# A change to a kernel

A Trainium2 kernel in Tile for eight cores. Each change is traced through the code before it is run; then its result is given, and at the end why.

## The inputs

From the reference program:

~~~python
D_MODEL = 2048
BATCH = 1
SEQ = 512
DEPTH = 1
HEAD_DIM = 64
N_HEADS_TOTAL = D_MODEL // HEAD_DIM
N_HEADS_A = N_HEADS_TOTAL // 4
N_KV_A = N_HEADS_A // 4
N_HEADS_B = N_HEADS_TOTAL // 4
N_HEADS_C = N_HEADS_TOTAL // 2
BLOCK = 128
WINDOW_A = 128
DILATED_PAIRS = ((128, 1), (512, 4), (2048, 16))
N_BUCKETS = 32
T5_MAX_DIST = 2048
D_FF = 256 * (-(-(8 * D_MODEL // 3) // 256))
CONV_WIDTH = 3
EPS = 1e-6
NEG_INF = -1e30
A_Q = N_HEADS_A * HEAD_DIM
A_KV = N_KV_A * HEAD_DIM
B_W = N_HEADS_B * HEAD_DIM
C_W = N_HEADS_C * HEAD_DIM
IN_WIDTH = A_Q + 2 * A_KV + 3 * B_W + 3 * C_W
MIX_WIDTH = A_Q + B_W + C_W
kernel_name = "hymba_style_swa_stickbreak_dilated_convffn"
_drawn_inputs = setup_float32
def setup_float32(seed: int = 0) -> dict:
    key = jax.random.key(0)
    ks = jax.random.split(key, 20)
    f32 = jnp.float32
    def nrm(k, shape, scale):
        return jax.random.normal(k, shape, f32) * scale
    return {
        "x": nrm(ks[0], (BATCH, SEQ, D_MODEL), 1.0),
        "attn_norm": 1.0 + nrm(ks[1], (DEPTH, D_MODEL), 0.02),
        "w_in": nrm(ks[2], (DEPTH, D_MODEL, IN_WIDTH), D_MODEL ** -0.5),
        "a_q_gain": 1.0 + nrm(ks[3], (DEPTH, HEAD_DIM), 0.02),
        "a_k_gain": 1.0 + nrm(ks[4], (DEPTH, HEAD_DIM), 0.02),
        "a_sinks": nrm(ks[5], (DEPTH, N_HEADS_A), 0.5),
        "c_q_gain": 1.0 + nrm(ks[6], (DEPTH, HEAD_DIM), 0.02),
        "c_k_gain": 1.0 + nrm(ks[7], (DEPTH, HEAD_DIM), 0.02),
        "rel_bias_table": nrm(ks[8], (N_BUCKETS, N_HEADS_A + N_HEADS_C), 0.5),
        "mix_out_gain": 1.0 + nrm(ks[9], (DEPTH, MIX_WIDTH), 0.02),
        "w_out": nrm(ks[10], (DEPTH, MIX_WIDTH, D_MODEL), MIX_WIDTH ** -0.5),
        "ffn_norm": 1.0 + nrm(ks[11], (DEPTH, D_MODEL), 0.02),
        "w_up": nrm(ks[12], (DEPTH, D_MODEL, 2 * D_FF), D_MODEL ** -0.5),
        "conv_w": nrm(ks[13], (DEPTH, CONV_WIDTH, 2 * D_FF), CONV_WIDTH ** -0.5),
        "conv_b": nrm(ks[14], (DEPTH, 2 * D_FF), 0.02),
        "w_down": nrm(ks[15], (DEPTH, D_FF, D_MODEL), D_FF ** -0.5),
    }
def setup_float32(seed=0):
    import zlib
    import numpy as np
    out = dict(_drawn_inputs(seed))
    spreads = {}
    factors = {'a_q_gain': 6.564,
     'a_k_gain': 8.0,
     'a_sinks': 57.318,
     'c_q_gain': 5.033,
     'c_k_gain': 5.436,
     'mix_out_gain': 3.636,
     'ffn_norm': 5.068,
     'conv_b': 5.098}
    for name, (base, spread) in spreads.items():
        noise = np.random.default_rng([zlib.crc32(name.encode()), seed]).standard_normal(out[name].shape)
        drawn = base * np.exp(spread * noise) if base else spread * noise
        out[name] = __import__('jax').numpy.asarray(drawn.astype(out[name].dtype))
    for name, factor in factors.items():
        out[name] = (out[name] * factor).astype(out[name].dtype)
    return out
def setup_inputs():
    return {k: jnp.asarray(v).astype(jnp.bfloat16) for k, v in setup_float32(0).items()}
~~~

## The kernel

This version passes the check below.

~~~python
import math
import numpy as np
import ml_dtypes
import concourse.bass as bass
import concourse.tile as tile
from concourse import mybir
F32, BF, HF = mybir.dt.float32, mybir.dt.bfloat16, mybir.dt.float16
ACT = mybir.ActivationFunctionType
OP = mybir.AluOpType
GROUP = [list(range(8))]
EIGHT = ("core_a", "core_b", "hbm")
EPS = 1e-6
def input_shard_spec():
    return {
        "w_out": (None, None, EIGHT),
        "w_down": (None, None, EIGHT),
        "a_sinks": (None, EIGHT),
        "ffn_norm": (None, EIGHT),
    }
def _bucket(d):
    d = np.maximum(d, 0)
    large = 16 + (np.log(np.maximum(d, 1).astype(np.float32) / np.float32(16)) / np.float32(math.log(128.0))
                  * np.float32(16)).astype(np.int32)
    return np.where(d < 16, d, np.minimum(large, 31))
def _constants():
    p = np.arange(128)
    eye = np.eye(128)
    ind = np.zeros((128, 128))
    ind[:64, 0] = 1
    ind[64:, 1] = 1
    ind[:, 2] = 1
    c16 = np.concatenate([
        eye,
        (p[:, None] >= p[None, :]).astype(float),
        np.ones((128, 128)),
        (p[:, None] < p[None, :]).astype(float),
        np.where(p[:, None] >= p[None, :], 30000.0, 0),
        eye[::-1],
        (p[:, None] // 64 == p[None, :] // 64) / 64.0,
        ind,
    ], axis=1).astype(np.float16)
    d = 511 - np.arange(640)
    oh = ((_bucket(d)[None, :] == np.arange(32)[:, None]) & (d >= 0)[None, :]).astype(ml_dtypes.bfloat16)
    cnt = (d <= 128).astype(int) + (d % 4 == 0) + (d % 16 == 0)
    with np.errstate(divide="ignore"):
        lc = np.where((d >= 0) & (cnt > 0), np.log(np.maximum(cnt, 1)), -1e30)
    la = np.where((d >= 0) & (d <= 127), 0.0, -1e30)
    lm = np.stack([la, lc, lc]).astype(np.float32)
    return c16, oh, lm
def kernel(tc, ins, outs):
    nc = tc.nc
    out = outs[0]
    pid = nc.sync.partition_id()
    pidg = nc.gpsimd.partition_id()
    c16n, ohn, lmn = _constants()
    w_in, w_up = ins["w_in"][0], ins["w_up"][0]
    x = ins["x"][0]
    from contextlib import ExitStack
    with ExitStack() as top:
        pool = lambda **kw: top.enter_context(tc.tile_pool(**kw))
        cons = pool(name="cons", bufs=1)
        psum = top.enter_context(tc.psum_pool(name="psum", bufs=1))
        work = pool(name="work", bufs=3)
        def bank(tag, bufs):
            def get(shape, dt=F32):
                return psum.tile(shape, dt, name="p" + tag, tag=tag, bufs=bufs)
            return get
        pa, pb, pc, po = bank("a", 2), bank("b", 3), bank("c", 2), bank("o", 1)
        E = mybir.EngineType
        manual = lambda: tc.manual_schedule(engines={E.PE, E.Activation, E.DVE, E.Pool})
        def behind(ins, first, cls=mybir.DependencyClass.Sync):
            tc.add_manual_dep(ins.ins, first.ins.name, mybir.DependencyInfo(cls, mybir.DependencyReason.DATA),
                              reason="order")
        long = pool(name="long", bufs=1)
        attp = tc.tile_pool(name="att", bufs=1, side="right")
        att = attp.__enter__()
        p1 = tc.tile_pool(name="p1", bufs=1)
        p1c = p1.__enter__()
        dram = pool(name="dram", bufs=1, space=bass.MemoryType.DRAM)
        paced = []
        def load(**kw):
            paced.append(nc.sync.dma_start(**kw))
            if len(paced) > 4:
                behind(paced[-1], paced[-5])
            return paced[-1]
        z0 = long.tile([128, 12288], BF, name="z0", tag="z")
        xn = [z0[:, t * 2048:(t + 1) * 2048] for t in range(4)]
        xr = [a.bitcast(HF) for a in xn]
        for t in range(4):
            load(out=xn[t], in_=x[t * 128:(t + 1) * 128, :])
        wv = w_in.rearrange("(k p) c -> p k c", p=128)
        kv = pid // 4
        def load_in(name, *segs, step=16):
            w = p1c.tile([128, 16, sum(n for _, n in segs)], BF, name=name)
            dst = 0
            for src, n in segs:
                for k in range(0, 16, step):
                    load(out=w[:, k:k + step, dst:dst + n], in_=wv[:, k:k + step, bass.ds(src, n)])
                dst += n
            return w
        w_cq = load_in("w_cq", (2304 + pid * 128, 128), step=8)
        w_ck = load_in("w_ck", (3328 + pid * 128, 128), step=8)
        w_abq = load_in("w_abq", (pid * 64, 64), (768 + pid * 64, 64))
        w_abk = load_in("w_abk", (512 + kv * 64, 64), (1280 + pid * 64, 64))
        w_v = load_in("w_v", (4352 + pid * 128, 128), (640 + kv * 64, 64), (1792 + pid * 64, 64))
        wo = att.tile([128, 16, 256], BF, name="wo")
        w_out = ins["w_out"][0]
        load(out=wo[:, 0:8, :], in_=w_out[1024:2048, :].rearrange("(r p) c -> p r c", p=128))
        load(out=wo[0:64, 8:16, :], in_=w_out[0:512, :].rearrange("(r p) c -> p r c", p=64))
        load(out=wo[64:128, 8:16, :], in_=w_out[512:1024, :].rearrange("(r p) c -> p r c", p=64))
        xres = att.tile([128, 4, 256], BF, name="xres")
        load(out=xres[:], in_=x[:, bass.ds(pid * 256, 256)].rearrange("(t p) c -> p t c", p=128))
        wuv = w_up.rearrange("(k p) c -> p k c", p=128)
        def load_up(w, dst, src, n, step=4):
            return [load(out=w[:, k:k + step, dst:dst + n], in_=wuv[:, k:k + step, bass.ds(src + pid * 704, n)])
                    for k in range(0, 16, step)]
        wu1 = long.tile([128, 16, 640], BF, name="wu1")
        load_up(wu1, 0, 0, 384)
        load_up(wu1, 384, 5632, 256)
        wu2 = long.tile([128, 16, 768], BF, name="wu2", tag="z")
        load_up(wu2, 0, 384, 320)
        c16 = cons.tile([128, 1024], HF, name="c16")
        oh = cons.tile([32, 640], BF, name="oh")
        lm = cons.tile([3, 640], F32, name="lm")
        ident, tri, ones, strict, big, flip = (c16[:, i * 128:(i + 1) * 128] for i in range(6))
        an = cons.tile([16, 128], BF, name="an")
        tab = cons.tile([32, 3], BF, name="tab")
        sm = cons.tile([36, 128], BF, name="sm")
        sink = cons.tile([128, 1], BF, name="sink")
        sinkf = cons.tile([128, 1], F32, name="sinkf")
        cv = cons.tile([8, 768], BF, name="cv")
        cbf = cons.tile([128, 384], BF, name="cbf")
        c32 = cons.tile([128, 256], F32, name="c32")
        identb, blk, ind = cbf[:, 0:128], cbf[:, 128:256], cbf[:, 256:384]
        ident32, ones32 = c32[:, 0:128], c32[:, 128:256]
        epsc = cons.tile([128, 1], F32, name="epsc")
        mhalf = cons.tile([128, 12], F32, name="mhalf")
        gan = cons.tile([128, 16], F32, name="gan")
        strip = cons.tile([128, 3, 512], F32, name="strip")
        vec = cons.tile([3, 640], F32, name="vec")
        vecd = dram.tile([3, 640], F32, name="vecd")
        col = cons.tile([128, 36], F32, name="col")
        qg = cons.tile([128, 2], F32, name="qg")
        colv = cons.tile([128, 6, 8], F32, name="colv")
        mixv = cons.tile([128, 4], F32, name="mixv")
        xT = p1c.tile([128, 16, 512], HF, name="xT")
        qC = att.tile([128, 512], HF, name="qC")
        kC = [att.tile([128, 512], HF, name=f"kC{h}") for h in range(2)]
        qAB = att.tile([128, 512], HF, name="qAB")
        kA = att.tile([128, 512], HF, name="kA")
        kB = att.tile([128, 512], HF, name="kB")
        nkB = att.tile([128, 512], HF, name="nkB")
        v = att.tile([128, 4, 2, 256], HF, name="v")
        gCt = att.tile([128, 8, 260], F32, name="gC")
        gC = gCt[:].bitcast(BF)
        payCt = att.tile([128, 260], F32, name="payC")
        payC = payCt[:].bitcast(BF)
        payABt = att.tile([128, 264], F32, name="payAB")
        payAB = payABt[:].bitcast(BF)
        gABt = att.tile([128, 8, 264], F32, name="gAB")
        gAB = gABt[:].bitcast(BF)
        junk = gABt[:, 0:4, :].bitcast(BF).rearrange("p a b -> p (a b)")
        sqC = att.tile([128, 512], BF, name="sqC")
        sqAB = att.tile([128, 512], BF, name="sqAB")
        pay0 = long.tile([128, 512], BF, name="pay0")
        pay1t = long.tile([128, 260], F32, name="pay1")
        gX0 = long.tile([128, 8, 512], BF, name="gX0")
        gX1t = long.tile([128, 8, 260], F32, name="gX1")
        gX1 = gX1t[:].bitcast(BF)
        sp = [att.tile([128, 512], HF, name=f"sp{j}") for j in range(4)]
        aB = [att.tile([128, 512], HF, name=f"aB{j}") for j in range(4)]
        with manual():
            nc.scalar.dma_start(out=c16[:], in_=nc.inline_tensor(c16n, "c16t")[:, :])
            nc.scalar.preload_act_table_set("natural_log_exp_and_others")
            nc.scalar.dma_start(out=oh[:], in_=nc.inline_tensor(ohn, "oht")[:, :])
            nc.scalar.dma_start(out=lm[:], in_=nc.inline_tensor(lmn, "lmt")[:, :])
            nc.vector.memset(sm[:], 0.0)
            nc.vector.memset(epsc[:], EPS)
            nc.vector.memset(mhalf[:], -0.5)
            nc.gpsimd.dma_start(out=an[:], in_=ins["attn_norm"][0].rearrange("(k p) -> k p", p=128))
            rb_t = ins["rel_bias_table"]
            with nc.allow_non_contiguous_dma("three columns"):
                nc.gpsimd.dma_start(out=tab[:, 0:1], in_=rb_t[:, bass.ds(pidg, 1)])
                nc.gpsimd.dma_start(out=tab[:, 1:3], in_=rb_t[:, bass.ds(8 + pidg * 2, 2)])
            for row, nm in ((32, "c_q_gain"), (33, "c_k_gain"), (34, "a_q_gain"), (35, "a_k_gain")):
                nc.gpsimd.dma_start(out=sm[row:row + 1, 0:64], in_=ins[nm][0:1, :])
            nc.gpsimd.tensor_copy(cbf[:, 0:128], ident)
            nc.gpsimd.tensor_copy(cbf[:, 128:384], c16[:, 768:1024])
            nc.gpsimd.dma_start(out=sm[0:2, :], in_=ins["ffn_norm"][0].rearrange("(k p) -> k p", p=128))
            def row_norm(t):
                ss = work.tile([128, 2], F32, name="ss", tag="w0", bufs=12)
                nc.scalar.activation(junk[:, 0:1280], xn[t][:, 0:1280], ACT.Square, accum_out=ss[:, 0:1])
                nc.vector.tensor_tensor_reduce(junk[:, 1280:2048], xn[t][:, 1280:2048], xn[t][:, 1280:2048], 1.0, 0.0,
                                               OP.mult, OP.add, ss[:, 1:2])
                rx = work.tile([128, 1], F32, name="rx", tag="w0", bufs=12)
                nc.vector.tensor_scalar(rx[:], ss[:, 0:1], ss[:, 1:2], 1.0 / 2048, OP.add, OP.mult)
                nc.scalar.activation(rx[:], rx[:], ACT.Ln, bias=epsc[:])
                nc.scalar.activation(rx[:], rx[:], ACT.Exp, scale=-0.5)
                nc.vector.tensor_scalar(xr[t], xn[t], rx[:], None, OP.mult)
            def turn_x(hh, kq):
                ts = slice(hh * 256, hh * 256 + 256)
                ps = (pa if kq % 8 else pc)([128, 4, 256], HF)
                for k in range(4):
                    for t in range(2):
                        nc.tensor.transpose(ps[:, k, t * 128:(t + 1) * 128],
                                            xr[2 * hh + t][:, (kq + k) * 128:(kq + k + 1) * 128], ident)
                if kq % 8:
                    nc.vector.tensor_tensor(xT[:, kq:kq + 4, ts], ps[:],
                                            gan[:, kq:kq + 4].unsqueeze(2).broadcast_to([128, 4, 256]), OP.mult)
                else:
                    for k in range(4):
                        nc.scalar.activation(xT[:, kq + k, ts], ps[:, k, :], ACT.Copy, scale=gan[:, kq + k:kq + k + 1])
            row_norm(0)
            ps = pb([128, 16], BF)
            nc.tensor.transpose(ps[:], an[:], identb[0:16, 0:16])
            nc.vector.tensor_copy(gan[:], ps[:])
            row_norm(1)
            row_norm(2)
            for a, b in ((0, 512), (512, 640)):
                ps = pb([3, b - a])
                nc.tensor.matmul(ps[:], lhsT=tab[:], rhs=oh[:, a:b], start=True, stop=True)
                nc.vector.tensor_tensor(vec[:, a:b], ps[:], lm[:, a:b], OP.add)
            nc.gpsimd.dma_start(out=vecd[:], in_=vec[:])
            nc.gpsimd.memset(kC[0][64:128], 0.0)
            nc.gpsimd.memset(kC[1][0:64], 0.0)
            mg = ins["mix_out_gain"]
            nc.gpsimd.dma_start(out=sm[2:3, :], in_=mg[0:1, bass.ds(1024 + pidg * 128, 128)])
            for h in range(2):
                nc.gpsimd.dma_start(out=sm[3:4, 64 * h:64 * h + 64], in_=mg[0:1, bass.ds(512 * h + pidg * 64, 64)])
            nc.gpsimd.tensor_copy(sm[32:36, 64:128], sm[32:36, 0:64])
            base = vecd[:]
            skew = bass.AP(tensor=base.tensor, offset=base.offset, ap=[[1, 128], [640, 3], [1, 512]])
            nc.gpsimd.dma_start(out=strip[:], in_=skew)
            nc.gpsimd.dma_start(out=sink[:], in_=ins["a_sinks"][0:1, 0:1].broadcast_to([128, 1]))
            nc.gpsimd.dma_start(out=cv[0:6, 0:704],
                                in_=ins["conv_w"][0].rearrange("i (h c) -> (i h) c", h=2)[:, bass.ds(pidg * 704, 704)])
            nc.gpsimd.dma_start(out=cv[6:8, 0:704],
                                in_=ins["conv_b"].rearrange("o (h c) -> (o h) c", h=2)[:, bass.ds(pidg * 704, 704)])
            nc.gpsimd.memset(kA[64:128], 0.0)
            nc.gpsimd.memset(kB[0:64], 0.0)
            nc.gpsimd.memset(nkB[0:64], 0.0)
            nc.gpsimd.memset(v[:, :, :, 64:192], 0.0)
            nc.gpsimd.tensor_copy(c32[:, 0:128], ident)
            nc.gpsimd.tensor_copy(c32[:, 128:256], ones)
            nc.gpsimd.tensor_copy(sinkf[:], sink[:])
            nc.gpsimd.tensor_copy(cv[:, 704:768], cv[:, 640:704])
            row_norm(3)
            for hh in range(2):
                for kq in range(0, 16, 4):
                    turn_x(hh, kq)
            class Proj:
                def __init__(self, w):
                    self.w, self.k = w, 0
                    self.ps = pa([128, 512])
                def run(self, n):
                    for k in range(self.k, self.k + n):
                        nc.tensor.matmul(self.ps[:], lhsT=self.w[:, k, :], rhs=xT[:, k, :], start=(k == 0), stop=(k == 15))
                    self.k += n
            def norm_sq(ps, rows):
                sq = work.tile([128, 512], BF, name="sq", tag="w1", bufs=12)
                nc.scalar.activation(sq[0:rows], ps[0:rows], ACT.Square)
                return sq
            def norm_out(dst, ps, sq, gain, rows, rev):
                ms = pb([128, 512])
                nc.tensor.matmul(ms[0:rows], lhsT=blk[0:rows, 0:rows], rhs=sq[0:rows], start=True, stop=True)
                rs = work.tile([128, 512], F32, name="rs", tag="w2", bufs=5)
                nc.scalar.activation(rs[0:rows], ms[0:rows], ACT.Ln, bias=epsc[0:rows])
                nc.scalar.activation(rs[0:rows], rs[0:rows], ACT.Exp, scale=-0.5)
                for d, a, b in dst:
                    f = (lambda t: t.rearrange("p (i q) -> p i q", i=4)) if rev else (lambda t: t)
                    o = f(d)[:, :, ::-1] if rev else d
                    nc.vector.scalar_tensor_tensor(o, f(ps[a:b]), gain[a:b], f(rs[a:b]), OP.mult, OP.mult)
            class Soft:
                def __init__(self, q, k, strip_h, i, lo, sinks):
                    self.n = n = (i + 1 - lo) * 128
                    self.lo, self.i, self.sinks = lo, i, sinks
                    s = pb([128, n])
                    nc.tensor.matmul(s[:], lhsT=q[:, i * 128:(i + 1) * 128], rhs=k[:, lo * 128:(i + 1) * 128],
                                     start=True, stop=True)
                    neg = work.tile([128, 512], F32, name="neg", tag="w2", bufs=5)
                    st = self.st = work.tile([128, 4], F32, name="st", tag="w0", bufs=12)
                    nc.vector.tensor_tensor_reduce(neg[:, 0:n], s[:], strip_h[:, 512 - n:512], 1.0, -3e38, OP.add, OP.max, st[:, 0:1])
                    if sinks:
                        nc.vector.tensor_scalar(st[:, 1:2], st[:, 0:1], sinkf[:], -1.0, OP.max, OP.mult)
                    else:
                        nc.vector.tensor_scalar(st[:, 1:2], st[:, 0:1], -1.0, None, OP.mult)
                    p = self.p = work.tile([128, 512], HF, name="p", tag="w1", bufs=12)
                    nc.scalar.activation(p[:, 0:n], neg[:, 0:n], ACT.Exp, bias=st[:, 1:2], accum_out=st[:, 2:3])
                    if sinks:
                        nc.scalar.activation(st[:, 3:4], sinkf[:], ACT.Exp, bias=st[:, 1:2])
                def turn(self):
                    st, p, n = self.st, self.p, self.n
                    if self.sinks:
                        nc.vector.tensor_tensor(st[:, 2:3], st[:, 2:3], st[:, 3:4], OP.add)
                    ri = work.tile([128, 1], F32, name="ri", tag="w0", bufs=12)
                    nc.vector.reciprocal(ri[:], st[:, 2:3])
                    fr = work.tile([128, 128], HF, name="fr", tag="w1", bufs=12)
                    nc.vector.tensor_scalar(fr[:], flip, ri[:], None, OP.mult)
                    self.ps = pc([128, n])
                    for j in range(n // 128):
                        nc.tensor.matmul(self.ps[:, j * 128:(j + 1) * 128], lhsT=p[:, j * 128:(j + 1) * 128], rhs=fr[:],
                                         start=True, stop=True)
                def keep(self, act):
                    self.pt = att.tile([128, self.n], HF, name="pt", tag=f"pt{self.n}", bufs=4)
                    if act:
                        nc.scalar.activation(self.pt[:], self.ps[:], ACT.Copy)
                    else:
                        nc.vector.tensor_copy(self.pt[:], self.ps[:])
            class Values:
                def __init__(self, c0, g, t):
                    self.g, self.t = g, t
                    self.ps = pa([128, 128])
                    for k in range(16):
                        nc.tensor.matmul(self.ps[:], lhsT=xT[:, k, t * 128:(t + 1) * 128], rhs=w_v[:, k, c0:c0 + 128],
                                         start=(k == 0), stop=(k == 15))
                def keep(self):
                    nc.vector.tensor_copy(v[:, self.t, self.g, 0:64], self.ps[:, 0:64])
                    nc.scalar.activation(v[:, self.t, self.g, 192:256], self.ps[:, 64:128], ACT.Copy)
            def stick_z(j):
                n = 512 - 128 * j
                z = pb([128, n])
                nc.tensor.matmul(z[:], lhsT=kB[:, j * 128:(j + 1) * 128], rhs=qAB[:, j * 128:512], start=True, stop=True)
                az = work.tile([128, 512], F32, name="az", tag="w2", bufs=5)
                nc.vector.tensor_scalar(az[:, 0:n], z[:], 40.0, None, OP.min)
                nc.scalar.activation(az[:, 0:n], az[:, 0:n], ACT.Exp)
                nc.scalar.activation(az[:, 0:n], az[:, 0:n], ACT.Ln, bias=1.0)
                return z, az
            def stick_sp(j, z, az):
                n = 512 - 128 * j
                nc.vector.tensor_tensor(sp[j][:, 0:n], z[:], az[:, 0:n], OP.max)
                nc.vector.tensor_tensor(sp[j][:, 0:128], sp[j][:, 0:128], strict, OP.mult)
            def stick_e(j):
                n = 512 - 128 * j
                e = pb([128, n])
                nc.tensor.matmul(e[:], lhsT=nkB[:, j * 128:(j + 1) * 128], rhs=qAB[:, j * 128:512], start=True, stop=False)
                nc.tensor.matmul(e[:, 0:128], lhsT=ident, rhs=big, start=False, stop=False)
                for jj in range(j + 1, 4):
                    nc.tensor.matmul(e[:, (jj - j) * 128:n], lhsT=ones, rhs=sp[jj][:, 0:512 - 128 * jj], start=False, stop=False)
                nc.tensor.matmul(e[:], lhsT=tri, rhs=sp[j][:, 0:n], start=False, stop=True)
                nc.scalar.activation(aB[j][:, 0:n], e[:], ACT.Exp, scale=-1.0)
            cq = Proj(w_cq)
            cq.run(16)
            sq_q = norm_sq(cq.ps, 128)
            ps = pb([128, 36], BF)
            nc.tensor.transpose(ps[:], sm[:], identb[0:36, 0:36])
            nc.vector.tensor_copy(col[:], ps[:])
            nc.vector.tensor_scalar(qg[:], col[:, 32:36:2], 0.125, None, OP.mult)
            ck = Proj(w_ck)
            ck.run(8)
            norm_out([(qC[:], 0, 128)], cq.ps, sq_q, qg[:, 0:1], 128, True)
            ck.run(8)
            sq_k = norm_sq(ck.ps, 128)
            abq = Proj(w_abq)
            abq.run(4)
            norm_out([(kC[0][0:64], 0, 64), (kC[1][64:128], 64, 128)], ck.ps, sq_k, col[:, 33:34], 128, False)
            abq.run(12)
            nc.scalar.activation(qAB[64:128], abq.ps[64:128], ACT.Copy, scale=0.125)
            sq_q = norm_sq(abq.ps, 64)
            units = [(i, h) for i in range(4) for h in range(2)]
            soft = {}
            def start_c(u):
                i, h = units[u]
                soft[u] = Soft(qC, kC[h], strip[:, 1 + h, :], i, 0, False)
            abk = Proj(w_abk)
            start_c(0)
            abk.run(4)
            norm_out([(qAB[0:64], 0, 64)], abq.ps, sq_q, qg[:, 1:2], 64, True)
            start_c(1)
            abk.run(4)
            soft[0].turn()
            start_c(2)
            abk.run(4)
            soft[0].keep(False)
            soft[1].turn()
            start_c(3)
            abk.run(4)
            nc.vector.tensor_copy(kB[64:128], abk.ps[64:128])
            nc.scalar.activation(nkB[64:128], abk.ps[64:128], ACT.Copy, scale=-1.0)
            sq_k = norm_sq(abk.ps, 64)
            soft[1].keep(True)
            soft[2].turn()
            vals = Values(0, 0, 0)
            z3 = stick_z(3)
            soft[2].keep(False)
            norm_out([(kA[0:64], 0, 64)], abk.ps, sq_k, col[:, 35:36], 64, False)
            vals.keep()
            soft[3].turn()
            start_c(4)
            vals = Values(0, 0, 1)
            soft[3].keep(True)
            stick_sp(3, *z3)
            z2 = stick_z(2)
            start_c(5)
            vals.keep()
            vals = Values(0, 0, 2)
            soft[4].turn()
            stick_sp(2, *z2)
            vals.keep()
            soft[4].keep(False)
            start_c(6)
            vals = Values(0, 0, 3)
            soft[5].turn()
            z1 = stick_z(1)
            soft[5].keep(True)
            vals.keep()
            start_c(7)
            vals = Values(128, 1, 0)
            soft[6].turn()
            stick_sp(1, *z1)
            stick_e(3)
            vals.keep()
            soft[6].keep(False)
            z0_ = stick_z(0)
            vals = Values(128, 1, 1)
            soft[7].turn()
            stick_e(2)
            vals.keep()
            soft[7].keep(False)
            stick_sp(0, *z0_)
            start_a = lambda i: Soft(qAB, kA, strip[:, 0, :], i, max(0, i - 1), True)
            sa = [start_a(0)]
            vals = Values(128, 1, 2)
            stick_e(1)
            sa.append(start_a(1))
            vals.keep()
            vals = Values(128, 1, 3)
            sa[0].turn()
        def finish(o, pay, gain, sqt):
            nc.scalar.activation(sqt[:], o[:], ACT.Square)
            nc.vector.tensor_scalar(pay, o[:], gain, None, OP.mult)
        with tc.collective(replica_groups=GROUP, shared_outs=[gCt[:], gABt[:], gX0[:], gX1t[:]], sems=4) as cc:
            with manual():
                oC = po([128, 512])
                for i in range(4):
                    for h in range(2):
                        for j in range(i + 1):
                            nc.tensor.matmul(oC[:, i * 128:(i + 1) * 128], lhsT=v[:, j, 0, h * 128:(h + 1) * 128],
                                             rhs=soft[2 * i + h].pt[:, j * 128:(j + 1) * 128], start=(h == 0 and j == 0),
                                             stop=(h == 1 and j == i))
                stick_e(0)
                finish(oC, payC[:, 0:512], col[:, 2:3], sqC)
                vals.keep()
                sa[0].keep(False)
                stat = pb([128, 4])
                for t in range(4):
                    nc.tensor.matmul(stat[:, t:t + 1], lhsT=sqC[:, t * 128:(t + 1) * 128], rhs=ind[:, 2:3], start=True, stop=True)
                nc.vector.tensor_copy(payCt[:, 256:260], stat[:])
                incC = cc.remote_dma_broadcast_einops(gCt[:], payCt[:], remote_sem=cc.sems[0], repeat="R p f -> S p R f")
                sa.append(start_a(2))
                sa[1].turn()
                sa.append(start_a(3))
                sa[1].keep(True)
                sa[2].turn()
                sa[2].keep(False)
                sa[3].turn()
                sa[3].keep(True)
                oAB = po([128, 512])
                for i in range(4):
                    lo = max(0, i - 1)
                    for j in range(i + 1):
                        nc.tensor.matmul(oAB[:, i * 128:(i + 1) * 128], lhsT=v[:, j, 1, 128:256],
                                         rhs=aB[j][:, (i - j) * 128:(i - j + 1) * 128], start=(j == 0), stop=False)
                    for j in range(lo, i + 1):
                        nc.tensor.matmul(oAB[:, i * 128:(i + 1) * 128], lhsT=v[:, j, 1, 0:128],
                                         rhs=sa[i].pt[:, (j - lo) * 128:(j - lo + 1) * 128], start=False, stop=(j == i))
                finish(oAB, payAB[:, 0:512], col[:, 3:4], sqAB)
                stat = pb([128, 4, 2])
                for t in range(4):
                    nc.tensor.matmul(stat[:, t, :], lhsT=sqAB[:, t * 128:(t + 1) * 128], rhs=ind[:, 0:2], start=True, stop=True)
                nc.vector.tensor_copy(payABt[:, 256:264], stat[:].rearrange("p a b -> p (a b)"))
                incA = cc.remote_dma_broadcast_einops(gABt[:], payABt[:], remote_sem=cc.sems[1], repeat="R p f -> S p R f")
                trigAB = cc.last_trigger
                ps = pb([128, 6, 8], BF)
                for t in range(6):
                    nc.tensor.transpose(ps[:, t, :], cv[:, t * 128:(t + 1) * 128], identb[0:8, 0:8])
                nc.vector.tensor_copy(colv[:], ps[:])
                nc.vector.tensor_copy(mixv[0:64], colv[0:64, 5, 0:8:2])
                nc.vector.tensor_copy(mixv[64:128], colv[64:128, 5, 1:8:2])
            cc.wait_inc(cc.sems[0], incC, acquire=[gCt[:]])
            cc.wait_inc(cc.sems[1], incA, acquire=[gABt[:]])
            for l in load_up(wu2, 384, 5632 + 256, 384) + load_up(wu2, 320, 5632 + 640, 64, step=16):
                behind(l, trigAB)
            def token_scale(name, g, n, width):
                r = long.tile([128, n], F32, name=name)
                nc.vector.tensor_reduce(r[:], g.rearrange("p r f -> p f r"), mybir.AxisListType.X, OP.add)
                nc.vector.tensor_scalar(r[:], r[:], 1.0 / width, EPS, OP.mult, OP.add)
                nc.gpsimd.tensor_tensor(r[:], r[:], mhalf[:, 0:n], OP.pow)
                return r
            x1 = long.tile([128, 4, 256], F32, name="x1")
            ssx = long.tile([128, 4, 2], F32, name="ssx")
            rC = token_scale("rC", gCt[:, :, 256:260], 4, 1024)
            for t in range(4):
                ts = slice(t * 128, (t + 1) * 128)
                ps = pa([128, 256])
                for r in range(8):
                    nc.tensor.matmul(ps[:], lhsT=gC[:, r, ts], rhs=wo[:, r, :], start=(r == 0), stop=(r == 7))
                nc.vector.scalar_tensor_tensor(x1[:, t, :], ps[:], rC[:, t:t + 1], xres[:, t, :], OP.mult, OP.add)
            rAB = token_scale("rAB", gABt[:, :, 256:264], 8, 512)
            for h in range(2):
                hs = slice(h * 128, (h + 1) * 128)
                pT = pc([128, 512])
                for t in range(4):
                    ts = slice(t * 128, (t + 1) * 128)
                    pA = pa([128, 128])
                    pB = pb([128, 128])
                    for r in range(8):
                        nc.tensor.matmul(pA[:], lhsT=gAB[0:64, r, ts], rhs=wo[0:64, 8 + r, hs], start=(r == 0), stop=(r == 7))
                        nc.tensor.matmul(pB[:], lhsT=gAB[64:128, r, ts], rhs=wo[64:128, 8 + r, hs], start=(r == 0), stop=(r == 7))
                    xt = x1[:, t, hs]
                    nc.vector.scalar_tensor_tensor(xt, pA[:], rAB[:, 2 * t:2 * t + 1], xt, OP.mult, OP.add)
                    nc.vector.scalar_tensor_tensor(xt, pB[:], rAB[:, 2 * t + 1:2 * t + 2], xt, OP.mult, OP.add)
                    jk = work.tile([128, 128], BF, name="jk", tag="w1", bufs=12)
                    nc.scalar.activation(jk[:], xt, ACT.Square, accum_out=ssx[:, t, h:h + 1])
                    nc.tensor.transpose(pT[:, ts], xt, ident32)
                if h == 0:
                    nc.vector.tensor_scalar(pay0[:], pT[:], col[:, 0:1], None, OP.mult)
                    inc = cc.remote_dma_broadcast_einops(gX0[:], pay0[:], remote_sem=cc.sems[2], repeat="R p f -> S p R f")
                    cc.wait_inc(cc.sems[2], inc, acquire=[gX0[:]])
                else:
                    nc.vector.tensor_scalar(pay1t[:, 0:256].bitcast(BF), pT[:], col[:, 1:2], None, OP.mult)
                    last_sq = nc.vector.tensor_tensor(pay1t[:, 256:260], ssx[:, :, 0], ssx[:, :, 1], OP.add)
                    inc = cc.remote_dma_broadcast_einops(gX1t[:], pay1t[:], remote_sem=cc.sems[3], repeat="R p f -> S p R f")
                    trigX = cc.last_trigger
                    cc.wait_inc(cc.sems[3], inc, acquire=[gX1t[:]])
        p1.__exit__(None, None, None)
        late = pool(name="late", bufs=1)
        wd = late.tile([128, 8, 6, 256], BF, name="wd")
        wdv = ins["w_down"][0].rearrange("(r q) c -> r q c", r=8)
        loads = []
        for r in range(8):
            loads.append(nc.sync.dma_start(out=wd[:, r, 0:5, :], in_=wdv[r, 0:640, :].rearrange("(t p) c -> p t c", p=128)))
        for b in (0, 64):
            loads.append(nc.sync.dma_start(out=wd[b:b + 64, :, 5, :], in_=wdv[:, 640:704, :].rearrange("r p c -> p r c")))
        for l in loads:
            behind(l, trigX)
        attp.__exit__(None, None, None)
        ffn = pool(name="ffn", bufs=1, side="right")
        set_silu = nc.scalar.preload_act_table_set("silu_and_others")
        tc.add_manual_dep(set_silu.ins, last_sq.ins.name, mybir.DependencyInfo(
            mybir.DependencyClass.Sync, mybir.DependencyReason.DATA), reason="after the last of the other functions")
        r2 = token_scale("r2", gX1t[:, :, 256:260], 4, 2048)
        r2ps = pb([128, 512])
        for t in range(4):
            dg = work.tile([128, 128], F32, name="dg", tag="w1", bufs=12)
            nc.vector.tensor_scalar(dg[:], ident32, r2[:, t:t + 1], None, OP.mult)
            nc.tensor.matmul(r2ps[:, t * 128:(t + 1) * 128], lhsT=ones32, rhs=dg[:], start=True, stop=True)
        r2b = ffn.tile([128, 512], F32, name="r2b")
        nc.vector.tensor_copy(r2b[:], r2ps[:])
        acts = [ffn.tile([128, 512], BF, name=f"act{t}") for t in range(5)]
        act5 = ffn.tile([128, 256], BF, name="act5")
        gact = [ffn.tile([128, 8, 512], BF, name=f"gact{t}") for t in range(5)]
        gact5 = ffn.tile([128, 8, 256], BF, name="gact5")
        gate_w = lambda t: (lambda k: wu1[:, k, t * 128:(t + 1) * 128]) if t < 3 else \
            (lambda k: wu2[:, k, (t - 3) * 128:(t - 2) * 128])
        up_w = lambda t: (lambda k: wu1[:, k, 384 + t * 128:512 + t * 128]) if t < 2 else \
            (lambda k: wu2[:, k, 384 + (t - 2) * 128:512 + (t - 2) * 128])
        turn = [0]
        def up(wcol):
            turn[0] += 1
            ps = (po if turn[0] % 3 == 0 else pa)([128, 512])
            for h in range(2):
                for r in range(8):
                    nc.tensor.matmul(ps[:], lhsT=wcol(2 * r + h), rhs=(gX1 if h else gX0)[:, r, 0:512],
                                     start=(h == 0 and r == 0), stop=(h == 1 and r == 7))
            return ps
        def conv(ps, tap):
            u = work.tile([128, 516], BF, name="u", tag="w1", bufs=12)
            nc.gpsimd.memset(u[:, 0:4], 0.0)
            nc.vector.tensor_tensor(u[:, 4:516], ps[:], r2b[:], OP.mult)
            c = work.tile([128, 512], BF, name="c", tag="w1", bufs=12)
            nc.scalar.activation(c[:], u[:, 4:516], ACT.Identity, bias=tap(3), scale=tap(2))
            nc.vector.scalar_tensor_tensor(c[:], u[:, 3:515], tap(1), c[:], OP.mult, OP.add)
            nc.vector.scalar_tensor_tensor(c[:], u[:, 2:514], tap(0), c[:], OP.mult, OP.add)
            return c
        with tc.collective(replica_groups=GROUP, shared_outs=[g[:] for g in gact] + [gact5[:]], sems=6) as cc:
            for t in range(5):
                g = conv(up(gate_w(t)), lambda i: colv[:, t, 2 * i:2 * i + 1])
                w = conv(up(up_w(t)), lambda i: colv[:, t, 2 * i + 1:2 * i + 2])
                s = work.tile([128, 512], BF, name="s", tag="w1", bufs=12)
                nc.scalar.activation(s[:], g[:], ACT.Silu)
                nc.vector.tensor_tensor(acts[t][:], s[:], w[:], OP.mult)
                inc = cc.remote_dma_broadcast_einops(gact[t][:], acts[t][:], remote_sem=cc.sems[t], repeat="R p f -> S p R f")
                cc.wait_inc(cc.sems[t], inc, acquire=[gact[t][:]])
            g = conv(up(lambda k: wu2[:, k, 256:384]), lambda i: mixv[:, i:i + 1])
            s = work.tile([128, 512], BF, name="s", tag="w1", bufs=12)
            nc.scalar.activation(s[64:128], g[0:64], ACT.Silu)
            for hh in range(2):
                hs = slice(hh * 256, hh * 256 + 256)
                nc.vector.tensor_tensor(act5[hh * 64:hh * 64 + 64], s[64:128, hs], g[64:128, hs], OP.mult)
            inc = cc.remote_dma_broadcast_einops(gact5[:], act5[:], remote_sem=cc.sems[5], repeat="R p f -> S p R f")
            cc.wait_inc(cc.sems[5], inc, acquire=[gact5[:]])
        fin = ffn.tile([128, 4, 256], BF, name="fin")
        gfin = [ffn.tile([128, 8, 256], BF, name=f"gfin{t}", tag=f"gfin{t}") for t in range(4)]
        pd = [(pb if t < 2 else pc)([128, 256]) for t in range(4)]
        def down(tt, t, first):
            for r in range(8):
                nc.tensor.matmul(pd[t][:], lhsT=gact[tt][:, r, t * 128:(t + 1) * 128], rhs=wd[:, r, tt, :],
                                 start=(first and r == 0), stop=False)
        for tt in range(3):
            for t in range(4):
                down(tt, t, tt == 0)
        with tc.collective(replica_groups=GROUP, shared_outs=[g[:] for g in gfin], sems=4) as cc:
            for pair in ((0, 2), (1, 3)):
                for t in pair:
                    down(3, t, False)
                    down(4, t, False)
                for r in range(8):
                    for t in pair:
                        b = t // 2 * 64
                        nc.tensor.matmul(pd[t][:], lhsT=gact5[b:b + 64, r, (t % 2) * 128:(t % 2) * 128 + 128],
                                         rhs=wd[b:b + 64, r, 5, :], start=False, stop=(r == 7))
                for t in pair:
                    nc.vector.tensor_tensor(fin[:, t, :], pd[t][:], x1[:, t, :], OP.add)
                    inc = cc.remote_dma_broadcast_einops(gfin[t][:], fin[:, t, :], remote_sem=cc.sems[t], repeat="R p f -> S p R f")
                    cc.wait_inc(cc.sems[t], inc, acquire=[gfin[t][:]])
                    nc.scalar.dma_start(out=out[0, t * 128:(t + 1) * 128, :], in_=gfin[t][:].rearrange("p a b -> p (a b)"))
~~~

## The check

Each version is built for the chip and then run in the instruction-level simulator with its race detector on. The run must end, and the outputs must be finite and agree with the reference within bounds. A version can fail by a data race, a semaphore race, a deadlock, NaN or inf, wrong values, a read of memory that it has not written, or a refusal by the build. The simulator fills memory that was never written with NaN and refuses most reads of bytes that still belong to an earlier tile. Tile gives a tile its slot at its first write; tiles of one tag take their slots in the order in which the code first writes them, while other ready work may be reordered; a deadlock over slots is found when the kernel is built.

## Change 1, to the kernel above

~~~diff
--- before.py
+++ after.py
@@ -65,7 +65,7 @@
             def get(shape, dt=F32):
                 return psum.tile(shape, dt, name="p" + tag, tag=tag, bufs=bufs)
             return get
-        pa, pb, pc, po = bank("a", 2), bank("b", 3), bank("c", 2), bank("o", 1)
+        pa, pb, pc = bank("a", 2), bank("b", 3), bank("c", 3)
         E = mybir.EngineType
         manual = lambda: tc.manual_schedule(engines={E.PE, E.Activation, E.DVE, E.Pool})
         def behind(ins, first, cls=mybir.DependencyClass.Sync):
@@ -144,12 +144,12 @@
         colv = cons.tile([128, 6, 8], F32, name="colv")
         mixv = cons.tile([128, 4], F32, name="mixv")
         xT = p1c.tile([128, 16, 512], HF, name="xT")
-        qC = att.tile([128, 512], HF, name="qC")
-        kC = [att.tile([128, 512], HF, name=f"kC{h}") for h in range(2)]
-        qAB = att.tile([128, 512], HF, name="qAB")
-        kA = att.tile([128, 512], HF, name="kA")
-        kB = att.tile([128, 512], HF, name="kB")
-        nkB = att.tile([128, 512], HF, name="nkB")
+        kC = att.tile([128, 512], HF, name="kC")
+        qC = [att.tile([128, 512], HF, name=f"qC{h}") for h in range(2)]
+        kAB = att.tile([128, 512], HF, name="kAB")
+        qA = att.tile([128, 512], HF, name="qA")
+        qB = att.tile([128, 512], HF, name="qB")
+        nqB = att.tile([128, 512], HF, name="nqB")
         v = att.tile([128, 4, 2, 256], HF, name="v")
         gCt = att.tile([128, 8, 260], F32, name="gC")
         gC = gCt[:].bitcast(BF)
@@ -221,8 +221,8 @@
                 nc.tensor.matmul(ps[:], lhsT=tab[:], rhs=oh[:, a:b], start=True, stop=True)
                 nc.vector.tensor_tensor(vec[:, a:b], ps[:], lm[:, a:b], OP.add)
             nc.gpsimd.dma_start(out=vecd[:], in_=vec[:])
-            nc.gpsimd.memset(kC[0][64:128], 0.0)
-            nc.gpsimd.memset(kC[1][0:64], 0.0)
+            nc.gpsimd.memset(qC[0][64:128], 0.0)
+            nc.gpsimd.memset(qC[1][0:64], 0.0)
             mg = ins["mix_out_gain"]
             nc.gpsimd.dma_start(out=sm[2:3, :], in_=mg[0:1, bass.ds(1024 + pidg * 128, 128)])
             for h in range(2):
@@ -236,9 +236,9 @@
                                 in_=ins["conv_w"][0].rearrange("i (h c) -> (i h) c", h=2)[:, bass.ds(pidg * 704, 704)])
             nc.gpsimd.dma_start(out=cv[6:8, 0:704],
                                 in_=ins["conv_b"].rearrange("o (h c) -> (o h) c", h=2)[:, bass.ds(pidg * 704, 704)])
-            nc.gpsimd.memset(kA[64:128], 0.0)
-            nc.gpsimd.memset(kB[0:64], 0.0)
-            nc.gpsimd.memset(nkB[0:64], 0.0)
+            nc.gpsimd.memset(qA[64:128], 0.0)
+            nc.gpsimd.memset(qB[0:64], 0.0)
+            nc.gpsimd.memset(nqB[0:64], 0.0)
             nc.gpsimd.memset(v[:, :, :, 64:192], 0.0)
             nc.gpsimd.tensor_copy(c32[:, 0:128], ident)
             nc.gpsimd.tensor_copy(c32[:, 128:256], ones)
@@ -261,7 +261,7 @@
                 nc.scalar.activation(sq[0:rows], ps[0:rows], ACT.Square)
                 return sq
             def norm_out(dst, ps, sq, gain, rows, rev):
-                ms = pb([128, 512])
+                ms = pc([128, 512])
                 nc.tensor.matmul(ms[0:rows], lhsT=blk[0:rows, 0:rows], rhs=sq[0:rows], start=True, stop=True)
                 rs = work.tile([128, 512], F32, name="rs", tag="w2", bufs=5)
                 nc.scalar.activation(rs[0:rows], ms[0:rows], ACT.Ln, bias=epsc[0:rows])
@@ -318,8 +318,8 @@
                     nc.scalar.activation(v[:, self.t, self.g, 192:256], self.ps[:, 64:128], ACT.Copy)
             def stick_z(j):
                 n = 512 - 128 * j
-                z = pb([128, n])
-                nc.tensor.matmul(z[:], lhsT=kB[:, j * 128:(j + 1) * 128], rhs=qAB[:, j * 128:512], start=True, stop=True)
+                z = pc([128, n])
+                nc.tensor.matmul(z[:], lhsT=kAB[:, j * 128:(j + 1) * 128], rhs=qB[:, j * 128:512], start=True, stop=True)
                 az = work.tile([128, 512], F32, name="az", tag="w2", bufs=5)
                 nc.vector.tensor_scalar(az[:, 0:n], z[:], 40.0, None, OP.min)
                 nc.scalar.activation(az[:, 0:n], az[:, 0:n], ACT.Exp)
@@ -331,8 +331,8 @@
                 nc.vector.tensor_tensor(sp[j][:, 0:128], sp[j][:, 0:128], strict, OP.mult)
             def stick_e(j):
                 n = 512 - 128 * j
-                e = pb([128, n])
-                nc.tensor.matmul(e[:], lhsT=nkB[:, j * 128:(j + 1) * 128], rhs=qAB[:, j * 128:512], start=True, stop=False)
+                e = pc([128, n])
+                nc.tensor.matmul(e[:], lhsT=kAB[:, j * 128:(j + 1) * 128], rhs=nqB[:, j * 128:512], start=True, stop=False)
                 nc.tensor.matmul(e[:, 0:128], lhsT=ident, rhs=big, start=False, stop=False)
                 for jj in range(j + 1, 4):
                     nc.tensor.matmul(e[:, (jj - j) * 128:n], lhsT=ones, rhs=sp[jj][:, 0:512 - 128 * jj], start=False, stop=False)
@@ -346,123 +346,107 @@
             nc.vector.tensor_copy(col[:], ps[:])
             nc.vector.tensor_scalar(qg[:], col[:, 32:36:2], 0.125, None, OP.mult)
             ck = Proj(w_ck)
-            ck.run(8)
-            norm_out([(qC[:], 0, 128)], cq.ps, sq_q, qg[:, 0:1], 128, True)
-            ck.run(8)
+            ck.run(4)
+            norm_out([(qC[0][0:64], 0, 64), (qC[1][64:128], 64, 128)], cq.ps, sq_q, qg[:, 0:1], 128, True)
+            ck.run(12)
             sq_k = norm_sq(ck.ps, 128)
             abq = Proj(w_abq)
-            abq.run(4)
-            norm_out([(kC[0][0:64], 0, 64), (kC[1][64:128], 64, 128)], ck.ps, sq_k, col[:, 33:34], 128, False)
-            abq.run(12)
-            nc.scalar.activation(qAB[64:128], abq.ps[64:128], ACT.Copy, scale=0.125)
+            abq.run(3)
+            norm_out([(kC[:], 0, 128)], ck.ps, sq_k, col[:, 33:34], 128, False)
+            abq.run(13)
+            nc.scalar.activation(qB[64:128], abq.ps[64:128], ACT.Copy, scale=0.125)
             sq_q = norm_sq(abq.ps, 64)
-            units = [(i, h) for i in range(4) for h in range(2)]
-            soft = {}
-            def start_c(u):
-                i, h = units[u]
-                soft[u] = Soft(qC, kC[h], strip[:, 1 + h, :], i, 0, False)
             abk = Proj(w_abk)
-            start_c(0)
+            soft, start = [], [lambda i=i, h=h: Soft(qC[h], kC, strip[:, 1 + h, :], i, 0, False)
+                               for i in range(4) for h in range(2)]
+            start += [lambda i=i: Soft(qA, kAB, strip[:, 0, :], i, max(0, i - 1), True) for i in range(4)]
+            def begin():
+                if len(soft) < 12:
+                    soft.append(start[len(soft)]())
+            begin()
             abk.run(4)
-            norm_out([(qAB[0:64], 0, 64)], abq.ps, sq_q, qg[:, 1:2], 64, True)
-            start_c(1)
+            norm_out([(qA[0:64], 0, 64)], abq.ps, sq_q, qg[:, 1:2], 64, True)
+            begin()
+            nc.scalar.activation(nqB[64:128], abq.ps[64:128], ACT.Copy, scale=-0.125)
+            abk.run(4)
+            begin()
             abk.run(4)
             soft[0].turn()
-            start_c(2)
+            begin()
             abk.run(4)
             soft[0].keep(False)
+            nc.vector.tensor_copy(kAB[64:128], abk.ps[64:128])
+            sq_k = norm_sq(abk.ps, 64)
             soft[1].turn()
-            start_c(3)
-            abk.run(4)
-            nc.vector.tensor_copy(kB[64:128], abk.ps[64:128])
-            nc.scalar.activation(nkB[64:128], abk.ps[64:128], ACT.Copy, scale=-1.0)
-            sq_k = norm_sq(abk.ps, 64)
+            begin()
+            vals = Values(0, 0, 0)
             soft[1].keep(True)
+            norm_out([(kAB[0:64], 0, 64)], abk.ps, sq_k, col[:, 35:36], 64, False)
             soft[2].turn()
-            vals = Values(0, 0, 0)
-            z3 = stick_z(3)
+            begin()
+            nxt = Values(0, 0, 1)
+            vals.keep()
+            vals = nxt
+            zs = {3: stick_z(3)}
             soft[2].keep(False)
-            norm_out([(kA[0:64], 0, 64)], abk.ps, sq_k, col[:, 35:36], 64, False)
-            vals.keep()
-            soft[3].turn()
-            start_c(4)
-            vals = Values(0, 0, 1)
-            soft[3].keep(True)
-            stick_sp(3, *z3)
-            z2 = stick_z(2)
-            start_c(5)
-            vals.keep()
-            vals = Values(0, 0, 2)
-            soft[4].turn()
-            stick_sp(2, *z2)
-            vals.keep()
-            soft[4].keep(False)
-            start_c(6)
-            vals = Values(0, 0, 3)
-            soft[5].turn()
-            z1 = stick_z(1)
-            soft[5].keep(True)
-            vals.keep()
-            start_c(7)
-            vals = Values(128, 1, 0)
-            soft[6].turn()
-            stick_sp(1, *z1)
-            stick_e(3)
-            vals.keep()
-            soft[6].keep(False)
-            z0_ = stick_z(0)
-            vals = Values(128, 1, 1)
-            soft[7].turn()
-            stick_e(2)
-            vals.keep()
-            soft[7].keep(False)
-            stick_sp(0, *z0_)
-            start_a = lambda i: Soft(qAB, kA, strip[:, 0, :], i, max(0, i - 1), True)
-            sa = [start_a(0)]
-            vals = Values(128, 1, 2)
-            stick_e(1)
-            sa.append(start_a(1))
-            vals.keep()
-            vals = Values(128, 1, 3)
-            sa[0].turn()
+            stick_sp(3, *zs[3])
+            for u, (c0, g, t) in ((3, (0, 0, 2)), (4, (0, 0, 3)), (5, (128, 1, 0)), (6, (128, 1, 1)), (7, (128, 1, 2))):
+                if u < 6:
+                    zs[5 - u] = stick_z(5 - u)
+                soft[u].turn()
+                begin()
+                nxt = Values(c0, g, t)
+                vals.keep()
+                vals = nxt
+                soft[u].keep(u % 2 == 1)
+                if u < 6:
+                    stick_sp(5 - u, *zs[5 - u])
+                if u > 4:
+                    stick_e(8 - u)
         def finish(o, pay, gain, sqt):
             nc.scalar.activation(sqt[:], o[:], ACT.Square)
             nc.vector.tensor_scalar(pay, o[:], gain, None, OP.mult)
         with tc.collective(replica_groups=GROUP, shared_outs=[gCt[:], gABt[:], gX0[:], gX1t[:]], sems=4) as cc:
             with manual():
-                oC = po([128, 512])
+                vals.keep()
+                vals = Values(128, 1, 3)
+                oC = pa([128, 512])
                 for i in range(4):
                     for h in range(2):
                         for j in range(i + 1):
                             nc.tensor.matmul(oC[:, i * 128:(i + 1) * 128], lhsT=v[:, j, 0, h * 128:(h + 1) * 128],
                                              rhs=soft[2 * i + h].pt[:, j * 128:(j + 1) * 128], start=(h == 0 and j == 0),
                                              stop=(h == 1 and j == i))
-                stick_e(0)
+                soft[8].turn()
+                begin()
                 finish(oC, payC[:, 0:512], col[:, 2:3], sqC)
                 vals.keep()
-                sa[0].keep(False)
+                stick_e(0)
+                soft[8].keep(False)
+                soft[9].turn()
                 stat = pb([128, 4])
                 for t in range(4):
                     nc.tensor.matmul(stat[:, t:t + 1], lhsT=sqC[:, t * 128:(t + 1) * 128], rhs=ind[:, 2:3], start=True, stop=True)
                 nc.vector.tensor_copy(payCt[:, 256:260], stat[:])
                 incC = cc.remote_dma_broadcast_einops(gCt[:], payCt[:], remote_sem=cc.sems[0], repeat="R p f -> S p R f")
-                sa.append(start_a(2))
-                sa[1].turn()
-                sa.append(start_a(3))
-                sa[1].keep(True)
-                sa[2].turn()
-                sa[2].keep(False)
-                sa[3].turn()
-                sa[3].keep(True)
-                oAB = po([128, 512])
-                for i in range(4):
+                soft[9].keep(True)
+                soft[10].turn()
+                oAB = pa([128, 512])
+                def mix_ab(i):
                     lo = max(0, i - 1)
                     for j in range(i + 1):
                         nc.tensor.matmul(oAB[:, i * 128:(i + 1) * 128], lhsT=v[:, j, 1, 128:256],
                                          rhs=aB[j][:, (i - j) * 128:(i - j + 1) * 128], start=(j == 0), stop=False)
                     for j in range(lo, i + 1):
                         nc.tensor.matmul(oAB[:, i * 128:(i + 1) * 128], lhsT=v[:, j, 1, 0:128],
-                                         rhs=sa[i].pt[:, (j - lo) * 128:(j - lo + 1) * 128], start=False, stop=(j == i))
+                                         rhs=soft[8 + i].pt[:, (j - lo) * 128:(j - lo + 1) * 128], start=False, stop=(j == i))
+                mix_ab(0)
+                soft[10].keep(False)
+                soft[11].turn()
+                mix_ab(1)
+                soft[11].keep(True)
+                mix_ab(2)
+                mix_ab(3)
                 finish(oAB, payAB[:, 0:512], col[:, 3:4], sqAB)
                 stat = pb([128, 4, 2])
                 for t in range(4):
@@ -557,7 +541,7 @@
         turn = [0]
         def up(wcol):
             turn[0] += 1
-            ps = (po if turn[0] % 3 == 0 else pa)([128, 512])
+            ps = (pa, pa, pb, pc)[turn[0] % 4]([128, 512])
             for h in range(2):
                 for r in range(8):
                     nc.tensor.matmul(ps[:], lhsT=wcol(2 * r + h), rhs=(gX1 if h else gX0)[:, r, 0:512],
~~~

### Trace

1. The hunks in order.
   - Banks: `pa, pb, pc = bank("a", 2), bank("b", 3), bank("c", 3)`; tag `o` goes and `c` gains a bank.
   - Operands: one `kC`, two zero-padded `qC`, one `kAB`, and padded `qA`, `qB`, `nqB`.
   - The memsets move to the padded query tiles.
   - `norm_out`, `stick_z` and `stick_e` take their PSUM from `pc`; `stick_z` and `stick_e` read the new operands.
   - The attention order is rewritten: `soft` is a list of 12, filled by `begin()`; `Values` runs one tile ahead.
   - In the collective, `oC` and `oAB` come from `pa`, and `mix_ab(i)` is interleaved with the last turns.
   - `up` picks from `(pa, pa, pb, pc)`.

2. Space. PSUM has 2+3+3 = 8 banks, as 2+3+2+1 had; the largest tile is 512 fp32, one bank. In SBUF seven [128, 512] HF tiles replace seven. Both `po` calls for `oC` and `oAB` and the one in `up` are replaced, so no use of the removed name is left.

3. Is the score still right with the padding on the query side? `Soft` contracts 128 rows. `qC[0]` has rows 64:128 zeroed by `nc.gpsimd.memset(qC[0][64:128], 0.0)`, `qC[1]` rows 0:64; the other halves come from `norm_out([(qC[0][0:64], 0, 64), (qC[1][64:128], 64, 128)], ..., True)`. The reversal by 128-blocks stays on the query. `kC[:]` is written over all 128 rows, unreversed. The product equals the old one. In `norm_out` the tensor and scalar operands start at 0 or 64 together.

4. The stick path. `z` is `kAB` against `qB`, whose rows 0:64 are zero and whose rows 64:128 are 0.125 times the projection. `e` used (-k)(0.125q) and now uses k(-0.125q): the sign moves exactly. Zero times NaN would be NaN, so are `kAB[0:64]` written before `stick_z(3)`? `norm_out([(kAB[0:64], 0, 64)], ...)` stands after `soft[1].keep(True)`, well before `zs = {3: stick_z(3)}`, and `tensor_copy(kAB[64:128], abk.ps[64:128])` earlier still. Every byte is written and finite.

5. Run of `begin()`: units 0, 1, 2 before any turn; 3 after `soft[0].turn()`, 4 after turn 1, 5 after turn 2; the loop u = 3..7 begins 6..10; the collective begins 11 after turn 8. That makes twelve. Units 8 to 11 are the A heads: unit 8 begins at u = 5, after `kAB` and `qA` are complete. Each `soft[u].turn()` finds a unit begun at least two turns earlier. The lambdas bind `i` and `h` by default arguments.

6. Could a `pa` slot wait on an instruction later in the fixed order? Two slots. `abq` first writes in `abq.run(3)`, after the first `norm_out` read `cq.ps`. `abk` first writes after `norm_out([(kC[:], 0, 128)], ck.ps...)`. `Values(0,0,0)` needs `abq`: its last reader, the `nqB` activation, stands above it. `Values(0,0,1)` needs `abk`: the `kAB` copy, the square and `norm_out` stand above it. At u = 3, `Values(0,0,2)` needs the slot of (0,0,0), already kept; at u = 7, `Values(128,1,2)` needs (128,1,0), kept at u = 6. Then `vals.keep()` drains (128,1,2), so `Values(128,1,3)` and `oC` each find one slot. `oAB` follows `vals.keep()` for the last one. No backward wait.

7. The same for `pc`, three slots, with turn-PSUM as t and norms as ms. First writes run ms, ms, ms, t0, t1, ms, t2, z3, z2, t3, z1, t4, z0, t5, e3, t6, e2, t7, e1, t8, e0, t9, t10, t11.
   - z3 displaces t1, kept before the fourth norm.
   - t3 displaces t2: `soft[2].keep(False)` precedes the loop.
   - z1 displaces z3, read by `stick_sp(3, ...)`; t4 displaces z2, read at the end of u = 3.
   - t6 displaces z0, whose `stick_sp` ends at u = 5.
   - t10 displaces t8, kept before `soft[9].turn()`; t11 displaces e0, read by its own Exp.
   
   The long-lived z tiles are therefore always read before their slot returns.

8. `pb` now holds scores, whose only reader follows at once, and the `stat` tiles, copied directly. No cycle can form there.

9. Work tags. `w0`: at most about four open `st` plus a short `ri`, of 12. `w1`: a few open `p`, one `fr` and one `sq`, of 12. `w2`: one `az` may stay open across a `neg`, of 5. The tag `pt256` gets five tiles in four slots: units 2, 3, 9, 10, 11. Does unit 11 wait for ever? It displaces unit 2, whose reader is the `oC` loop, issued before `soft[11].keep(True)`. That closes it.

10. `stick_e` inputs: e3 at u = 5, e2 at u = 6, e1 at u = 7, e0 in the collective. `stick_sp` for 3, 2, 1, 0 ends by u = 5, in front of e3 at the same trip. All four `aB` exist before `mix_ab(0)`.

11. Accumulation in `oAB`. The Trainium skill's PSUM page says a start clears the written bits of the whole bank in the quadrants written, so two open groups there would break. Each `mix_ab(i)` closes its column group before the next starts, and the interleaved `soft[11].turn()` writes another bank. `mix_ab(1)` reads unit 9, kept earlier; `mix_ab(3)` reads unit 11 after its keep, and `v[:, 3, 1]` after the last `vals.keep()`. `oC` likewise needs units 0 to 7, all kept by u = 7, and `v` group 0, whose t = 3 is kept at u = 5.

12. Two readers in one bank: `abq.ps` is read by ScalarE at 64:128 and by VectorE at 0:64, which are different quadrants; the same page allows that. `abk.ps[64:128]` is copied by VectorE while the Square reads 0:64, again apart. Moreover Tile orders same-bank pairs within a tensor.

13. The feed-forward part. `turn[0]` runs 1 to 11: pa, pb, pc, pa, and so on, so turn 10 is `pb` and turn 11 `pc`. Then `pd` takes two `pb` and two `pc` slots and holds them to the end. Could `pd` starve an `up`? The first write of `pd` is in `down`, after all eleven `up` calls in the code, and one tag keeps code order; each `up` tile is freed by the multiply with `r2b`. `r2ps` is written before turn 2. Two of three banks remain enough in each tag.

14. The sends keep their sources and semaphores: `payCt` and `payABt` are complete before each broadcast, and `incC`, `incA` and `trigAB` are unmoved relative to their waits. No new ordering hole appears.

15. Weighing. No fault was found. The riskiest new access is the full-height read of `kAB` by `stick_z(3)`, closed by the earlier `norm_out([(kAB[0:64], 0, 64)], ...)` and the copy to `kAB[64:128]`; next is the three-slot `pc` rotation, closed in step 7. The version is expected to pass.

Verdict before the run: it passes the check (chance of passing: 90 in 100).

### Result

The version passed the check.

## Why change 1 passed

A near version read memory that it had not written, or went out of bounds:

~~~text
concourse.bass_interp.WorkerFailure: Worker process crashed during simulation: 1 (exit code 1), 2 (exit code 1), 3 (exit code 1), 4 (exit code 1), 5 (exit code 1), 6 (exit code 1), 7 (exit code 1), 8 (exit code 1)
Worker 1 raised RuntimeError: Attempt to read data for sbuf tensor kAB_184 (id: 40) accessed memory that's partially uninitialized
(The other workers' errors are in this exception's `raised`, and on stderr.)
~~~

From that version to this one:

~~~diff
--- before.py
+++ after.py
@@ -382,5 +382,4 @@
             vals = Values(0, 0, 0)
             soft[1].keep(True)
-            zs = {3: stick_z(3)}
             norm_out([(kAB[0:64], 0, 64)], abk.ps, sq_k, col[:, 35:36], 64, False)
             soft[2].turn()
@@ -389,4 +388,5 @@
             vals.keep()
             vals = nxt
+            zs = {3: stick_z(3)}
             soft[2].keep(False)
             stick_sp(3, *zs[3])
~~~

The change moves the zero padding from keys to queries. In the old kernel `stick_z` read `kB`, whose rows 0:64 came from `nc.gpsimd.memset(kB[0:64], 0.0)`, so of `kB` it needed only the `abk` copy into rows 64:128. Now it reads `lhsT=kAB[:, j * 128:(j + 1) * 128]` over all 128 partitions. The zeros in `qB[0:64]` cancel the A-head keys arithmetically, but the read still touches those bytes.

`kAB[0:64]` has one writer, `norm_out([(kAB[0:64], 0, 64)], ...)`; rows 64:128 come from `nc.vector.tensor_copy(kAB[64:128], abk.ps[64:128])`. In this version `zs = {3: stick_z(3)}` stands after both, and the later score units and `stick_e` calls stand later still.

The near version placed `zs = {3: stick_z(3)}` after the copy but in front of that `norm_out`. Its message, "sbuf tensor kAB_184 ... partially uninitialized", fits exactly half the tile being written; it names no rows or reader, but `zs = {3: stick_z(3)}` is the only line that moved between the two versions and nothing else in front of that `norm_out` reads `kAB`, so the read is the matmul of `stick_z(3)` on rows 0:64. The rule is the checker's: a matmul's read of unwritten operand bytes is refused, whatever multiplies them. A dependency tracker can order a read only behind a write already issued.

The three-slot `pc` rotation also holds, since each displaced tile's last reader is issued earlier.

On a chip. No chip run of this version is shown, and a pass in the simulator leaves that open.

The trace in hindsight. The forecast was right. Step 4 decided it: it asked whether `kAB[0:64]` is written before `stick_z(3)` and closed the question with the `norm_out` line, the very order that the near version lacked.

Step 5 is false in "at least two turns earlier": unit 0 has no turn before its own and unit 1 has one, `soft[0].turn()`; from unit 2 on two turns intervene.

Step 13 is false in "Two of three banks remain enough": `pd` holds two banks in each of `pb` and `pc`, so one remains, and no later tile asks for it.

Steps 7 and 8 list too few tiles. In `pc` four `turn_x` tiles come before the first norm and two `pT` tiles come after t11. `pb` also holds the transposes for `gan`, `col` and `colv`, the `vec` products and `pB`. Each is read by instructions that directly follow its last write or, for `pT`, close the same trip, so the conclusions stand.

The pass settles, for the build and the simulator, the open doubts about slot order in `pa`, `pc` and `pt256`.

To carry over. When zero padding moves from one matmul operand to the other, check that the newly unpadded operand is fully written before its first full-height read, because zeros on the other side do not excuse reading unwritten rows.
